# A change to a kernel

A Trainium2 kernel in raw Bass. Each change is traced through the code before it is run; then its result is given, and at the end why.

## The inputs

From the reference program:

~~~python
D_MODEL = 4096
BATCH = 1
SEQ = 256
DEPTH = 1
CHUNK = 64
WINDOW = 128
WIN_CHUNKS = WINDOW // CHUNK
ATTN_HEAD_DIM = 128
ATTN_Q_HEADS = D_MODEL // 256
ATTN_KV_HEADS = ATTN_Q_HEADS // 4
ATTN_WIDTH = ATTN_Q_HEADS * ATTN_HEAD_DIM
KV_WIDTH = ATTN_KV_HEADS * ATTN_HEAD_DIM
HGRN_HEADS = D_MODEL // 256
HGRN_EXPAND = 128
HGRN_HEAD_V = 128
HGRN_WIDTH = HGRN_HEADS * HGRN_EXPAND
HGRN_V_WIDTH = HGRN_HEADS * HGRN_HEAD_V
SPLITS = (ATTN_WIDTH, KV_WIDTH, KV_WIDTH, ATTN_WIDTH,
          HGRN_WIDTH, HGRN_WIDTH, HGRN_V_WIDTH, HGRN_V_WIDTH,
          D_MODEL, D_MODEL)
N_IN = int(sum(SPLITS))
SPLIT_POINTS = tuple(int(p) for p in np.cumsum(SPLITS)[:-1])
EPS = 1e-6
kernel_name = "hybrid_swa_sink_hgrn2_gated_merge"
_drawn_inputs = setup_inputs
def setup_inputs(seed: int = 0) -> dict:
    key = jax.random.key(seed)
    ks = jax.random.split(key, 10)
    f32 = jnp.float32
    x = jax.random.normal(ks[0], (BATCH, SEQ, D_MODEL), f32)
    norm_gain = 1.0 + 0.02 * jax.random.normal(ks[1], (DEPTH, D_MODEL), f32)
    w_in = jax.random.normal(ks[2], (DEPTH, D_MODEL, N_IN), f32) * D_MODEL ** -0.5
    attn_sinks = 0.5 * jax.random.normal(ks[3], (DEPTH, ATTN_Q_HEADS), f32)
    lb_logits = jax.random.normal(ks[4], (DEPTH + 1, HGRN_WIDTH), f32)
    hgrn_norm_gain = 1.0 + 0.02 * jax.random.normal(ks[5], (DEPTH, HGRN_V_WIDTH), f32)
    w_up_attn = jax.random.normal(ks[6], (DEPTH, ATTN_WIDTH, D_MODEL), f32) * ATTN_WIDTH ** -0.5
    w_up_hgrn = jax.random.normal(ks[7], (DEPTH, HGRN_V_WIDTH, D_MODEL), f32) * HGRN_V_WIDTH ** -0.5
    w_out = jax.random.normal(ks[8], (DEPTH, D_MODEL, D_MODEL), f32) * D_MODEL ** -0.5
    final_norm_gain = 1.0 + 0.02 * jax.random.normal(ks[9], (D_MODEL,), f32)
    return {"x": x, "norm_gain": norm_gain, "w_in": w_in, "attn_sinks": attn_sinks,
            "lb_logits": lb_logits, "hgrn_norm_gain": hgrn_norm_gain,
            "w_up_attn": w_up_attn, "w_up_hgrn": w_up_hgrn, "w_out": w_out,
            "final_norm_gain": final_norm_gain}
def setup_inputs(seed=0):
    import zlib
    import numpy as np
    out = dict(_drawn_inputs(seed))
    spreads = {}
    factors = {'norm_gain': 5.871, 'attn_sinks': 8.0, 'hgrn_norm_gain': 8.0, 'final_norm_gain': 2.81}
    for name, (base, spread) in spreads.items():
        noise = np.random.default_rng([zlib.crc32(name.encode()), seed]).standard_normal(out[name].shape)
        drawn = base * np.exp(spread * noise) if base else spread * noise
        out[name] = __import__('jax').numpy.asarray(drawn.astype(out[name].dtype))
    for name, factor in factors.items():
        out[name] = (out[name] * factor).astype(out[name].dtype)
    return out
~~~

## The kernel

This version passes the check below. Parts that the changes do not touch are left out, as marked.

~~~python
from contextlib import ExitStack
import concourse.bass as bass
from concourse import mybir
P = 128
F32 = mybir.dt.float32
F32R = mybir.dt.float32r
U32 = mybir.dt.uint32
ALU = mybir.AluOpType
ACT = mybir.ActivationFunctionType
AX = mybir.AxisListType
AX_X = AX.X
SEQ = 256
# ... lines 13 to 18 left out
GH = 4
# ... lines 20 to 22 left out
BLK = GH * HD
WID = HEADS * HD
UT = WID // P
NB = D // BLK
# ... lines 27 to 32 left out
C_GB = C_GA + D
HALVES = [P // 2 >> i for i in range(7)]
NL = len(HALVES)
INNER = range(1, NL - 1)
L_G = len(INNER)
L_END = L_G + 1
L_X = L_END + 1
SEEN = P + CHUNK
BACK_AT = [P // 2 // m - 1 for m in HALVES]
BACK = list(range(31, -1, -1))
T_LEV = 0
T_DIAG = T_LEV + NL * P // 2
T_AM = T_DIAG + P
T_SCAN = T_AM + P + SEEN
T_ID = T_SCAN + SEQ
T_MEAN = T_ID + P
T_BACK = T_MEAN
T_ALL = T_MEAN + P
X_CUTS = [0, 512, 1536, 2560, D]
SQ = 512
SQ_N = D // SQ
SQ_AT = [4 + 3 * i for i in range(SQ_N)]
FINAL = [0, BLK] + [D - BLK - i * 2 * BLK for i in (2, 1, 0)] + [D]
BY_DVE, BY_ACT = [0, 2, 4], [1, 3]
RING = 4
KEPT = 4
SPLIT = KT - RING - KEPT
WARM = 10
WARM_NEXT = 6
N_HG = GROUPS * 4 * KT
N_KV = N_HG + 2 * KT
N_AT = N_KV + GROUPS * 2 * KT
N_UP = N_AT + 2 * KT
N_UB = N_UP + NB * UT
N_OUT = N_UB + NB * UT
QUADS = 6
SPAN = 5
LEAD = 2
PAIR = [LEAD + SPAN * p + 3 for p in range(QUADS)]
UNITS = LEAD + QUADS * 7
BLOCKS = NB - 1
RAWS = 6
# ... lines 75 to 81 stand in the diff
    return b * UNITS + (k if k < LEAD else LEAD + 7 * ((k - LEAD) // SPAN) + (k - LEAD) % SPAN)
def quad_unit(b, p, i):
    return b * UNITS + LEAD + 7 * p + i
def is_pair(k):
    return k >= LEAD and (k - LEAD) % SPAN >= 3
def spent(b, k):
    if not is_pair(k):
        return plain_unit(b, k) + 1
    p, second = (k - LEAD) // SPAN, (k - LEAD) % SPAN == 4
    return quad_unit(b, p, S_HI if second else S_B11) + 1
LEVEL_ARGS = [22, 23, 24, 25, 26]
SUB = 32
SUBS = P // SUB
HG_TURN = {20: [0], 29: [1], 30: [2, 3], 0: [4], 8: [5, 6, 7], 9: [8, 9, 10], 10: [11, 12, 13], 11: [14, 15]}
B_TURN = {29: [0], 30: [1, 2], 31: [3], 0: [4], 8: [5, 6, 7], 9: [8, 9, 10], 10: [11, 12, 13], 11: [14, 15]}
B_HI_AT = [14, 15, 16, 17]
B_LO_AT = [28, 29, 30, 31]
FIRST_TURN = {17: [0, 1], **{k: [k - 16] for k in range(18, KT)}}
QA_FIRST = {14: [0], 16: [1], 18: [2, 3], 20: [4, 5], 21: [6, 7], 22: [8, 9], 23: [10, 11], 24: [12, 13], 25: [14, 15]}
QA_AT = {10: [0, 1], 11: [2, 3], 12: [4, 5], 14: [6, 7], 15: [8], 16: [9, 10], 17: [11], 19: [12, 13], 20: [14, 15]}
P_AT = {5: [0, 1, 2], 6: [3, 4, 5], 7: [6, 7, 8], 8: [9, 10, 11], 9: [12, 13, 14, 15]}
Y_FROM = 4
MIX_X = {6: 0, 8: 1, 10: 2, 12: 3}
MIX_SUM = {14: 0, 38: 1, 40: 2, 42: 3}
MIX_HI = {44: 0, 45: 1, 46: 2, 47: 3}
MIX_LO = {50: 0, 52: 1, 54: 2, 56: 3}
I_BACK = {14: [0], 16: [1], 20: [2], 31: [3]}
HG_STAGE = 12
HG_COPY = 16
MASK_AT = {13: [0, 1, 2, 3], 17: [4, 5, 6, 7]}
Y_AT = [0, 2] + [GH * (j - 1) for j in range(2, NB)]
def count(base, per=0, it=0):
    def c(k=0, unit=1):
        if isinstance(it, int):
            return (base + per * it + k) // unit
        assert per % unit == 0
        return it * (per // unit) + (base + k) // unit
    return c
def build(nc, x, norm_gain, w_in, attn_sinks, lb_logits, hgrn_norm_gain, w_up_attn, w_up_hgrn,
          w_out, final_norm_gain, tables, out):
    ctx = ExitStack()
    with ctx:
# ... lines 124 to 150 left out
        def at(base, name, shape, dt=F32):
            n = 4
            for s in shape[1:]:
                n *= s
            return nc.alloc_sbuf_tensor_at(name, shape, dt, offset=base), base + n
        a_hi, b1 = at(region_base, "a_hi", [P, UT, SEQ], F32R)
        a_lo, b2 = at(b1, "a_lo", [P, UT, SEQ], F32R)
        b_hi, b3 = at(b2, "b_hi", [P, UT, SEQ], F32R)
        b_lo, _ = at(b3, "b_lo", [P, UT, SEQ], F32R)
        decay, q = at(region_base, "decay", [P, L_X + 1, SEQ])
        at_m, q = at(q, "at_m", [P, TT, P])
        fg, q = at(q, "fg", [P, SEQ])
        kf, q = at(q, "kf", [P, SEQ])
        gl, _ = at(q, "gl", [P, SEQ])
        near, q = at(q, "near", [P, SEQ])
        own_hi, q = at(q, "own_hi", [P, SEQ], F32R)
        own_lo, q = at(q, "own_lo", [P, SEQ], F32R)
        ones, q = at(q, "ones", [P, P], F32R)
        qd, q = at(q, "qd", [P, len(INNER), SEQ // 2])
        cross, q = at(q, "cross", [P, P])
        osq, q = at(q, "osq", [P, TT, P])
        msq, q = at(q, "msq", [P, 8])
        rs, q = at(q, "rs", [P, 8])
        bb, q = at(q, "bb", [P, TT, BLK])
        turn_h, q = at(q, "turn_h", [P, TT, BLK])
        land_h, q = at(q, "land_h", [P, GH, SEQ])
        assert q <= b2
        x_in, q = at(region_base, "x_in", [P, TT, D])
        vrow, q = at(q, "vrow", [80, P])
        lbw, q = at(q, "lbw", [P, 80])
        xr, q = at(region_base, "xr", [P, TT, D])
        fgain, q = at(q, "fgain", [P, D])
        sq_o, q = at(q, "sq_o", [P, BLK])
        raw_g, _ = at(raw_base, "raw_g", [P, RAWS, 2, BLK])
        lo_g, _ = at(raw_base, "lo_g", [P, RAWS, 2, BLK], F32R)
        mixes = []
        q = region_base
        for name in ("sum_e", "dif_f"):
            m_hi, q = at(q, name + "_hi", [P, QUADS, P], F32R)
            m_lo, q = at(q, name + "_lo", [P, QUADS, P], F32R)
            mixes.append((m_hi, m_lo))
        (e_hi, e_lo), (f_hi, f_lo) = mixes
        g_hi, q2 = at(kv_base, "dif_g_hi", [P, QUADS, P], F32R)
        g_lo, _ = at(q2, "dif_g_lo", [P, QUADS, P], F32R)
# ... lines 195 to 200 stand in the diff
        tlo, q = at(q, "tlo", [P, 4, BLK], F32R)
        assert q == q2
        hx2, q = at(q, "hx2", [P, 2, BLK], F32R)
        assert q <= proj_base
        hx3, _ = at(tab_base, "hx3", [P, 2, BLK], F32R)
        proj, _ = at(proj_base, "proj", [P, NB, GH * SEQ])
        kept_hi, q = at(proj_base, "kept_hi", [P, KEPT, BLK], F32R)
        kept_lo, q = at(q, "kept_lo", [P, KEPT, BLK], F32R)
        sq_x, q = at(proj_base, "sq_x", [P, SQ])
        sq_v, q = at(q, "sq_v", [P, SQ])
        warm, q = at(q, "warm", [P, P])
        q = proj_base + 4 * 4 * GH * SEQ
        s_sb, q = at(q, "s_sb", [P, P + SEQ])
        p_t, q = at(q, "p_t", [P, 3, P])
        qw, q = at(q, "qw", [P, SEQ])
        aa, q = at(q, "aa", [P, TT, HD])
        mx, q = at(q, "mx", [P, 8])
        negm, q = at(q, "negm", [P, 8])
        rowsum, q = at(q, "rowsum", [P, 8])
        esink, q = at(q, "esink", [P, 8])
        den, q = at(q, "den", [P, 8])
        rden, q = at(q, "rden", [P, 8])
        turn_a, q = at(q, "turn_a", [P, TT, BLK])
        assert q <= proj_base + 4 * NB * GH * SEQ
        sig_b = k_att[:, :, :].rearrange("p h t -> p (h t)").rearrange("p (t n) -> p t n", t=TT)
        y_row = v_att
        his = [w_hi[:, 0:2, :], w_hi[:, 2:4, :], hx2[:, :, :], hx3[:, :, :]]
        acc = ctx.enter_context(nc.psum_tensor("acc", [P, 2, 2 * BLK], F32))
        lev = ctx.enter_context(nc.psum_tensor("lev", [P, 2 * 512], F32))
        mis = ctx.enter_context(nc.psum_tensor("mis", [P, 512], F32))
        outp = ctx.enter_context(nc.psum_tensor("outp", [P, 512], F32))
        c11, c21, c12, c22 = lev[:, 0:BLK], lev[:, BLK:2 * BLK], mis[:, :], outp[:, :]
        b_p1, b_q6, b_p5, b_p7 = acc[:, 0, 0:BLK], acc[:, 0, BLK:2 * BLK], acc[:, 1, 0:BLK], acc[:, 1, BLK:2 * BLK]
        w_landed = [sem(f"w_landed{i}") for i in range(RING)]
        hi_ready = sem("hi_ready")
        lo_ready = sem("lo_ready")
        pe_done = sem("pe_done")
        tile0_done = sem("tile0_done")
        ident_in, tab_in, vec_in, sink_in = sem("ident_in"), sem("tab_in"), sem("vec_in"), sem("sink_in")
        x_landed = [sem(f"x_landed{i}") for i in range(len(X_CUTS) - 1)]
        eps_set, warm_set = sem("eps_set"), sem("warm_set")
        xsq, xsq_v = sem("xsq"), sem("xsq_v")
        xs_sum, xs_root, xs_rs = sem("xs_sum"), sem("xs_root"), sem("xs_rs")
        x_tr, h_hi_done, h_lo_done = sem("x_tr"), sem("h_hi_done"), sem("h_lo_done")
# ... lines 245 to 265 left out
        g_landed = [sem(f"g_landed{i}") for i in range(RAWS)]
        g_hi_ready, g_lo_ready, unit_done = sem("g_hi_ready"), sem("g_lo_ready"), sem("unit_done")
        t_summed, mix_x_done, mix_summed, mix_hi_done, mix_lo_done = sem("t_summed"), sem("mix_x_done"), sem("mix_summed"), sem("mix_hi_done"), sem("mix_lo_done")
        c_copied, p1_copied, drained, gate_done = sem("c_copied"), sem("p1_copied"), sem("drained"), sem("gate_done")
# ... lines 270 to 292 left out
        def own_table(t, i):
# ... lines 294 to 297 left out
            return blocks.unsqueeze(2).broadcast_to([P, P // 2 // m, m])
# ... lines 299 to 326 left out
        def _(sp):
# ... lines 328 to 374 left out
            def wait_spent(q):
                b, k = q // KT, q % KT
                sp.wait_ge(unit_done, spent(b, k))
                if is_pair(k):
                    sp.wait_ge(t_summed, 4 * (b * QUADS + (k - LEAD) // SPAN + 1))
            gates = w_in_r[:, :, C_GA:C_GA + 2 * D].rearrange("p c (two n) -> p c two n", two=2)
            for j in range(1, NB):
                for k in range(KT):
                    q = (j - 1) * KT + k
                    r = q % RAWS
                    if q >= RAWS:
                        wait_spent(q - RAWS)
                    elif q < RING:
# ... lines 388 to 390 left out
                    sp.dma_start(raw_g[:, r, :, :], gates[:, k, :, j * BLK:(j + 1) * BLK]).then_inc(g_landed[r], 16)
            fgain_rows = final_norm_gain.rearrange("(a d) -> a d", a=1).broadcast_to([P, D])
# ... lines 393 to 396 left out
            for r in range(RING):
                to = (r + SHIFT) % RING
                wait_spent(max(q for q in range(BLOCKS * KT) if q % RAWS == to))
# ... lines 400 to 422 left out
        def _(pe):
# ... lines 424 to 490 left out
            def keep_warm(times):
                for _ in range(times):
# ... lines 493 to 510 left out
            def hgrn_group(n, g, hd, prev_slot, side):
                before = [(i_copied, g), (silu_done, g), (staged, g * 2 + 1), (staged, g * 2 + 2)]
                for b in range(4):
                    free = before[b] if side or b >= 2 else None
                    for k in range(KT):
# ... lines 516 to 521 left out
                        elif b == 0 and k % 2 == 0 and k // 2 + 2 < KT // 2:
# ... lines 523 to 572 left out
            def plain(b, k):
                u, r = plain_unit(b, k), (b * KT + k) % RAWS
# ... lines 575 to 579 left out
                for o, half, tok, _ in meet:
# ... lines 581 to 586 left out
            def products(u, meet, start, stop):
                pe.wait_ge(g_hi_ready, u + 1)
                for o, (l_hi, l_lo), half, _, fresh in meet:
# ... lines 590 to 595 left out
            def quad(b, p):
                k = PAIR[p]
                r1, r2 = (b * KT + k) % RAWS, (b * KT + k + 1) % RAWS
# ... lines 599 to 602 left out
                if p == 0 and b:
                    pe.wait_ge(drained, DRAINS * b)
# ... lines 605 to 610 left out
                products(quad_unit(b, p, S_B11), [(b_p1, a11, 0, lo_g[:, r1, 0, :], True)], start, stop)
                products(quad_unit(b, p, S_T41), [(c21, a22, 0, tlo[:, T4, :], False), (b_p5, d, 1, tlo[:, T1, :], True)], start, stop)
                products(quad_unit(b, p, S_T23), [(b_q6, e, 0, tlo[:, T2, :], True), (b_p7, f, 1, tlo[:, T3, :], True)], start, stop)
# ... lines 614 to 626 left out
            project(count(N_OUT), [(c_copied, 4 * BLOCKS), (drained, DRAINS * BLOCKS)], True)
# ... lines 628 to 654 left out
        def _(act):
            def round_step(n, k, fresh=False, shift=0):
# ... lines 657 to 660 left out
                nc.scalar.activation(w_hi[:, k % RING, :], raw[:, (k // 2 + shift) % RING, k % 2, :], ACT.Copy).then_inc(hi_ready, 1)
            def round_last(n, k):
# ... lines 663 to 666 left out
                elif k >= SPLIT + KEPT:
                    act.wait_ge(pe_done, n(k - RING - KEPT + 1))
                to = kept_hi[:, k - SPLIT, :] if SPLIT <= k < SPLIT + KEPT else w_hi[:, k % RING, :]
                nc.scalar.activation(to, raw[:, (k // 2 + SHIFT) % RING, k % 2, :], ACT.Copy).then_inc(hi_ready, 1)
# ... lines 671 to 677 left out
            def hgrn_epilogue(b, par, n_end, slot, g, first=False):
                if b == 2:
                    act.wait_ge(pe_done, n_end)
                    act.wait_ge(q_turned, g + 1)
                    for t, to in enumerate((rows(slot + 2)[:, 0, :], turn_h[:, 1, :])):
                        m = nc.scalar.activation(to, acc[:, par, t * BLK:(t + 1) * BLK], ACT.Copy, scale=small[:, 8 + t:9 + t])
                    m.then_inc(i_copied, 1)
                elif b == 3:
                    act.wait_ge(pe_done, n_end)
                    scaled(rows(slot + 3), par, ACT.Silu).then_inc(silu_done, 1)
                elif b == 0:
# ... lines 689 to 694 left out
            def hgrn_copy(b, g, slot):
                act.wait_ge(f_turned if b == 0 else q_turned, g + 1)
                nc.scalar.activation(flat(slot + b), land_h[:, :, :].rearrange("p h t -> p (h t)"), ACT.Copy
# ... lines 698 to 706 left out
            def hgrn_side(k, hd, groups, slot, b, last=False):
                if k == 2:
                    act.wait_ge(own_mul, hd(1))
                    nc.scalar.activation(own_hi[:, :], gl[:, :], ACT.Copy).then_inc(own_hi_done, 1)
                if k == 13:
                    act.wait_ge(cross_done, hd(1))
                    nc.scalar.activation(cross[:, :], outp[:, SEQ:SEQ + P], ACT.Copy).then_inc(cross_copied, 1)
# ... lines 714 to 721 left out
                if k == 31 and last:
                    act.wait_ge(bb_tr, b + 1)
                    nc.scalar.activation(b_hi[:, bass.ds(hd(0), 1), :].rearrange("p one t -> p (one t)"), mis[:, 0:SEQ], ACT.Copy,
                                         scale=vec[:, bass.ds(hd(64), 1)]).then_inc(b_hi_done, 1)
            def b_rounded(k, hd):
                if k in B_HI_AT:
                    u = B_HI_AT.index(k)
                    nc.scalar.activation(b_hi[:, bass.ds(hd(u), 1), :].rearrange("p one t -> p (one t)"), land_h[:, u, :], ACT.Copy,
                                         scale=vec[:, bass.ds(hd(u + 64), 1)]).then_inc(b_hi_done, 1)
            def attn_side(k, hd):
# ... lines 732 to 738 left out
                if k == 15:
                    act.wait_ge(aa_tr, hd(1))
                    nc.scalar.activation(a_hi[:, bass.ds(hd(0), 1), :].rearrange("p one t -> p (one t)"), lev[:, 512:512 + SEQ], ACT.Copy
                                         ).then_inc(a_hi_done, 1)
            def attn_load(k, g, qslot, b):
                if k == 12:
                    nc.scalar.activation(qw[:, :], heads(qslot)[:, b, :], ACT.Copy, scale=SCALE).then_inc(qw_done, 1)
# ... lines 746 to 756 left out
            def input_pair(p):
                act.wait_ge(x_tr, p + 1)
                for i in range(2):
                    kt = 2 * p + i
                    m = nc.scalar.activation(h_hi[:, kt, :], spots[p % 4][:, i * SEQ:(i + 1) * SEQ], ACT.Copy, scale=vec[:, kt:kt + 1])
# ... lines 762 to 765 left out
            def hgrn_group(n, hd, g, slot, prev_slot, side, prior=None, first=False):
                for b in range(4):
                    for k in range(KT):
# ... lines 769 to 771 left out
                        if first and b == 0:
# ... lines 773 to 776 left out
                            if k == KT - 4:
                                act.dma_start(sink[:, :], attn_sinks.broadcast_to([P, HEADS])).then_inc(sink_in, 16)
# ... lines 779 to 809 left out
            for b in range(4):
                for k in range(KT):
# ... lines 812 to 816 left out
                    if k == HG_STAGE:
                        if b == 0:
                            hgrn_epilogue(3, 1, n(0), last_set, GROUPS)
                        elif b == 1:
                            act.wait_ge(i_turned, GROUPS)
                            stage(turn_h, 0, n(KT), ACT.Copy)
                        elif b == 2:
                            act.wait_ge(pe_done, n(2 * KT))
                            scaled(v_att, 1, ACT.Copy).then_inc(v_copied, 1)
                        elif b == 3:
                            act.wait_ge(k_turned, 1)
                            stage(turn_h, 0, n(3 * KT), ACT.Copy)
# ... lines 829 to 833 left out
                    elif k >= 16:
                        attn_load(k % 16, 0, 0, 0)
            with hinted(act, GROUPS) as g:
                n = count(N_KV, 2 * KT, g)
                hd = count(-GH, GH, g)
                for b in range(2):
                    for k in range(KT):
# ... lines 841 to 847 left out
                        if k == 7 and b == 1:
                            stage(turn_a, 0, n(KT), ACT.Copy)
                        if k == 25 and b == 1:
                            act.wait_ge(qa_turned, g)
                            nc.scalar.activation(flat((g % 2) * 2), flat(NB - 1), ACT.Copy).then_inc(qa_ready, 1)
# ... lines 853 to 872 left out
            def mix_round(v):
                if v in MIX_HI:
# ... lines 875 to 879 left out
                    nc.scalar.activation(to, mix_x[:, i, :, :], ACT.Copy).then_inc(mix_hi_done, 1)
            def ups(n, v):
                for k in range(UT):
# ... lines 883 to 886 left out
                    if k == 3 and 2 <= v <= NB:
                        act.wait_ge(pe_done, n(0))
                        nc.scalar.activation(flat(v - 1), acc[:, (v - 1) % 2, :], ACT.Copy).then_inc(up_copied, 1)
                    if k == 3 and NB + 2 <= v < 2 * NB - 1:
                        act.wait_ge(pe_done, n(0))
                        nc.scalar.activation(ub[:, v - 1 - NB - 1, :], acc[:, (v - 1) % 2, :], ACT.Copy).then_inc(up_copied, 1)
                    if k == 11 and v == 2 * NB - 1:
                        act.wait_ge(pe_done, n(UT // 2))
                        nc.scalar.activation(ub[:, BLOCKS - 2, :], acc[:, (v - 1) % 2, :], ACT.Copy).then_inc(up_copied, 1)
                    if v >= NB:
                        mix_round((v - NB) * UT + k)
            first_gates(count(N_AT))
            for v in range(2 * NB):
                ups(count(N_UP + v * UT), v)
            def free_hi(u):
                if u == 0:
                    act.wait_ge(pe_done, N_OUT - 2)
                elif u < HIS:
                    act.wait_ge(pe_done, N_OUT)
                else:
                    act.wait_ge(unit_done, u - HIS + 1)
            def round_plain(b, k):
                q, u = b * KT + k, plain_unit(b, k)
                act.wait_ge(g_landed[q % RAWS], (q // RAWS + 1) * 16)
                free_hi(u)
                nc.scalar.activation(his[u % HIS], raw_g[:, q % RAWS, :, :], ACT.Copy).then_inc(g_hi_ready, 1)
            def round_quad(b, p, i):
                u, q = quad_unit(b, p, i), b * KT + PAIR[p]
                if i == S_HI:
                    act.wait_ge(g_landed[(q + 1) % RAWS], ((q + 1) // RAWS + 1) * 16)
                    src, to = raw_g[:, (q + 1) % RAWS, :, :], his[u % HIS]
                elif i == S_B11:
                    act.wait_ge(g_landed[q % RAWS], (q // RAWS + 1) * 16)
                    src, to = raw_g[:, q % RAWS, 0, :], his[u % HIS][:, 0, :]
                else:
                    if i == S_T41:
                        act.wait_ge(t_summed, 4 * (b * QUADS + p + 1))
                    src, to = (tsum[:, 0:2, :] if i == S_T41 else tsum[:, 2:4, :]), his[u % HIS]
                free_hi(u)
                nc.scalar.activation(to, src, ACT.Copy).then_inc(g_hi_ready, 1)
            def keep_x(b):
                act.wait_ge(unit_done, plain_unit(b, KT - 3) + 1)
                act.wait_ge(y_turned, b + 1)
                nc.scalar.activation(gate[:, 1, 1, :], c22, ACT.Copy).then_inc(c_copied, 1)
            def keep_first(b):
                act.wait_ge(unit_done, quad_unit(b, QUADS - 1, S_HI) + 1)
                nc.scalar.activation(gate[:, 0, 0, :], c11, ACT.Copy).then_inc(c_copied, 1)
                nc.scalar.activation(gate[:, 0, 1, :], c12, ACT.Copy).then_inc(c_copied, 1)
            def keep_second(b):
                act.wait_ge(unit_done, quad_unit(b, QUADS - 1, S_T41) + 1)
                nc.scalar.activation(gate[:, 1, 0, :], c21, ACT.Copy).then_inc(c_copied, 1)
                nc.scalar.activation(p1[:, :], b_p1, ACT.Copy).then_inc(p1_copied, 1)
            def gate_sigmoid(b):
                act.wait_ge(drained, DRAINS * (b + 1))
                for t in range(TT):
                    m = nc.scalar.activation(gate[:, t, :, :], gate[:, t, :, :], ACT.Sigmoid, scale=small[:, 8 + t:9 + t])
                m.then_inc(gate_done, 1)
            def y_round(j):
                act.wait_ge(y_turned, j + 1)
                nc.scalar.activation(h_hi[:, j * GH:(j + 1) * GH, :], heads(j), ACT.Copy).then_inc(y_hi_done, 1)
            for b in range(BLOCKS):
                for k in range(LEAD):
                    round_plain(b, k)
                    if b == 0 and k == 0:
                        act.wait_ge(pe_done, N_OUT)
                        nc.scalar.activation(ub[:, BLOCKS - 1, :], acc[:, 1, :], ACT.Copy).then_inc(up_copied, 1)
                    if b and k == 0:
                        keep_first(b - 1)
                    if b and k == 1:
                        keep_second(b - 1)
                for p in range(QUADS):
                    for i in range(3):
                        round_plain(b, LEAD + SPAN * p + i)
                    for i in (S_HI, S_B11, S_T41, S_T23):
                        round_quad(b, p, i)
                        if b and p == 0 and i == S_B11:
                            gate_sigmoid(b - 1)
                    if b == BLOCKS - 1 and p in (3, 4):
                        act.wait_ge(unit_done, plain_unit(b, LEAD + SPAN * (p - 2)) + 1)
                        y_round(2 * (p - 3))
                        act.wait_ge(unit_done, quad_unit(b, p - 2, S_T23) + 1)
                        y_round(2 * (p - 3) + 1)
                keep_x(b)
            def project(n, first, a, last=False):
                for b in range(2):
                    for k in range(KT):
                        if first and b == 0 and k in Y_AT[EARLY_Y:]:
                            y_round(Y_AT.index(k))
                        if first and b == 0 and k in (0, 2):
                            act.wait_ge(unit_done, quad_unit(BLOCKS - 1, QUADS - 1, S_HI if k == 0 else S_B11) + 1)
                        if last and b == 1:
                            round_last(lambda i=0, unit=1: n(KT + i, unit), k)
                        else:
                            round_step(n, b * KT + k, shift=SHIFT)
                        if first and b == 0 and k == 1:
                            keep_first(BLOCKS - 1)
                        if first and b == 0 and k == 2:
# ... lines 984 to 1001 left out
            for t in range(TT):
# ... lines 1003 to 1007 left out
                for i in BY_ACT:
                    cols = slice(FINAL[i], FINAL[i + 1])
                    nc.scalar.activation(xr[:, t, cols], xr[:, t, cols], ACT.Copy, scale=small[:, 4 + t:5 + t]).then_inc(fin_s, 1)
        @block.vector
        def _(dve):
            def rest_step(n, k, shift=0):
                dve.wait_ge(hi_ready, n(k + 1))
                nc.vector.tensor_tensor(w_lo[:, k % RING, :], raw[:, (k // 2 + shift) % RING, k % 2, :],
                                        w_hi[:, k % RING, :].bitcast(F32), ALU.subtract).then_inc(lo_ready, 1)
# ... lines 1017 to 1021 left out
            def hgrn_turn(k, dst, done, places):
                for i in places.get(k, []):
                    m = turn_part(dst, turn_h, i)
                    if i == SUBS * SUBS - 1:
                        m.then_inc(done, 1)
            def rest_last(n, k):
# ... lines 1028 to 1030 left out
                nc.vector.tensor_tensor(lo, raw[:, (k // 2 + SHIFT) % RING, k % 2, :], hi.bitcast(F32), ALU.subtract).then_inc(lo_ready, 1)
            def hgrn_ahead(k, hd, f_count, slot, b):
                if k == 18:
# ... lines 1034 to 1036 left out
                    nc.vector.tensor_scalar(fg[:, :], f, oml[:, bass.ds(hd(0), 1)], lb[:, bass.ds(hd(0), 1)], ALU.mult, ALU.add).then_inc(fg_done, 1)
                    dve.wait_ge(fg_done, hd(1))
                    nc.vector.tensor_scalar(kf[:, 0:P], fg[:, 0:P], -1.0, 1.0, ALU.mult, ALU.add)
                    nc.vector.tensor_scalar(kf[:, P:SEQ], backward(fg[:, :]), -1.0, 1.0, ALU.mult, ALU.add).then_inc(kf_done, 1)
                if k == 21:
                    dve.wait_ge(ln_done, hd(1))
                    nc.vector.tensor_tensor_scan(g_view, tab[:, T_SCAN:T_SCAN + SEQ], gl[:, :], 0.0, ALU.mult, ALU.add).then_inc(g_done, 1)
                if k in LEVEL_ARGS:
# ... lines 1045 to 1050 left out
                    mid = gv[:, :, 1, 0:1].broadcast_to([P, SEQ // (2 * m), m])
                    nc.vector.tensor_tensor(dv[:, :, 0, :], mid, gv[:, :, 0, :], ALU.subtract)
                    last = nc.vector.tensor_tensor(dv[:, :, 1, :], gv[:, :, 1, :], mid, ALU.subtract)
                    if i == 4:
                        last.then_inc(dec_args, 1)
                if k == 28:
                    gv = g_view.rearrange("p (c t) -> p c t", t=CHUNK)
                    end = gv[:, :, CHUNK - 1:CHUNK].broadcast_to([P, CHUNKS, CHUNK])
                    nc.vector.tensor_tensor(decay[:, L_END, :].rearrange("p (c t) -> p c t", t=CHUNK), end, gv,
                                            ALU.subtract).then_inc(dec_args, 1)
            def hgrn_side(k, hd, z_count, slot, b, last=False):
# ... lines 1062 to 1067 left out
                if k == 3:
                    dve.wait_ge(own_hi_done, hd(1))
                    nc.vector.tensor_tensor(own_lo[:, :], gl[:, :], own_hi[:, :].bitcast(F32), ALU.subtract).then_inc(own_lo_done, 1)
# ... lines 1071 to 1131 left out
                if k == 31 and last:
                    dve.wait_ge(b_hi_done, hd(1))
                    hi = b_hi[:, bass.ds(hd(0), 1), :].rearrange("p one t -> p (one t)").bitcast(F32)
                    nc.vector.scalar_tensor_tensor(b_lo[:, bass.ds(hd(0), 1), :].rearrange("p one t -> p (one t)"), mis[:, 0:SEQ],
                                                   vec[:, bass.ds(hd(64), 1)], hi, ALU.mult, ALU.subtract).then_inc(b_lo_done, 1)
# ... lines 1137 to 1141 left out
            def b_rest(k, hd):
                if k in B_LO_AT:
                    u = B_LO_AT.index(k)
                    hi = b_hi[:, bass.ds(hd(u), 1), :].rearrange("p one t -> p (one t)").bitcast(F32)
                    nc.vector.scalar_tensor_tensor(b_lo[:, bass.ds(hd(u), 1), :].rearrange("p one t -> p (one t)"), land_h[:, u, :],
                                                   vec[:, bass.ds(hd(u + 64), 1)], hi, ALU.mult, ALU.subtract).then_inc(b_lo_done, 1)
            def attn_side(k, hd, z_count, zslot, b):
                cuts = (slice(0, P), slice(P + SEQ - SEEN, P + SEQ))
                if k == 1:
                    dve.wait_ge(score_done, hd(1))
                    nc.vector.tensor_tensor(s_sb[:, cuts[0]], lev[:, 0:P], tab[:, T_AM:T_AM + P], ALU.add)
                    nc.vector.tensor_tensor(s_sb[:, cuts[1]], lev[:, P:P + SEEN], tab[:, T_AM + P:T_AM + P + SEEN], ALU.add
# ... lines 1154 to 1171 left out
                if k == max(P_AT) + 1:
                    nc.vector.tensor_tensor(den[:, 0:TT], rowsum[:, 0:TT], esink[:, 0:TT], ALU.add).then_inc(den_done, 1)
# ... lines 1174 to 1183 left out
                if k == 15:
                    dve.wait_ge(a_hi_done, hd(1))
                    hi = a_hi[:, bass.ds(hd(0), 1), :].rearrange("p one t -> p (one t)").bitcast(F32)
                    nc.vector.tensor_tensor(a_lo[:, bass.ds(hd(0), 1), :].rearrange("p one t -> p (one t)"), lev[:, 512:512 + SEQ], hi,
                                            ALU.subtract).then_inc(a_lo_done, 1)
# ... lines 1189 to 1199 left out
            def input_pair(p):
                dve.wait_ge(h_hi_done, p + 1)
                for i in range(2):
                    kt = 2 * p + i
                    m = nc.vector.scalar_tensor_tensor(h_lo[:, kt, :], spots[p % 4][:, i * SEQ:(i + 1) * SEQ], vec[:, kt:kt + 1],
                                                       h_hi[:, kt, :].bitcast(F32), ALU.mult, ALU.subtract)
# ... lines 1206 to 1210 left out
            def lower_bound(k):
                if k == 1:
# ... lines 1213 to 1217 left out
                    nc.vector.tensor_tensor(lbw[:, 0:16], l0, lbw[:, 32:48], ALU.subtract)
                    nc.vector.tensor_tensor(lbw[:, 16:32], l1, lbw[:, 32:48], ALU.subtract).then_inc(lb_chain, 1)
                if k == 8:
                    dve.wait_ge(lb_exp, 1)
                    nc.vector.tensor_tensor(lbw[:, 48:64], lbw[:, 0:16], lbw[:, 16:32], ALU.add).then_inc(lb_chain, 1)
# ... lines 1223 to 1227 left out
                    nc.vector.tensor_scalar(oml[:, :], lb[:, :], -1.0, 1.0, ALU.mult, ALU.add).then_inc(lb_ready, 1)
# ... lines 1229 to 1248 left out
            def hgrn_group(n, hd, g, slot, prev_slot, side, prior=None):
                for b in range(4):
                    for k in range(KT):
# ... lines 1252 to 1265 left out
                        if not side and b == 0:
# ... lines 1267 to 1270 left out
                            if k == KT - 4:
                                dve.wait_ge(xsq, SQ_N)
                                dve.wait_ge(xsq_v, SQ_N)
                                for t in range(TT):
                                    nc.vector.tensor_reduce(small[:, 4 + t:5 + t], sums[:, t, :], AX_X, ALU.add).then_inc(xs_sum, 1)
# ... lines 1276 to 1283 left out
                        if not side and b == 1 and k == 0:
                            dve.wait_ge(h_lo_done, KT // 2)
                            nc.vector.memset(at_m[:, :, :], 0.0)
                            nc.vector.tensor_scalar(ones[:, :], ident, 0.0, 1.0, ALU.mult, ALU.add).then_inc(ones_set, 1)
# ... lines 1288 to 1301 left out
                        elif side:
# ... lines 1303 to 1358 left out
            def mix_step(v):
                if v in MIX_X:
# ... lines 1361 to 1364 left out
                    nc.vector.tensor_tensor(mix_x[:, i, :, :], view(h_hi, first).bitcast(F32), view(h_lo, first).bitcast(F32), ALU.add
                                            ).then_inc(mix_x_done, 1)
                if v in MIX_SUM:
                    i = MIX_SUM[v]
                    x22, x21, x11, x12 = (mix_x[:, c, :, :] for c in range(4))
                    if i == 0:
                        dve.wait_ge(mix_x_done, 4)
                        m = nc.vector.tensor_tensor(x22, x22, x21, ALU.subtract)
                    elif i == 1:
                        dve.wait_ge(mix_summed, 1)
                        m = nc.vector.tensor_tensor(x21, x11, x21, ALU.subtract)
                    elif i == 2:
                        dve.wait_ge(mix_summed, 2)
                        m = nc.vector.tensor_tensor(x11, x11, x22, ALU.add)
                    else:
                        dve.wait_ge(mix_summed, 3)
                        m = nc.vector.tensor_tensor(x12, x12, x11, ALU.subtract)
                    m.then_inc(mix_summed, 1)
                if v in MIX_LO:
                    i = MIX_LO[v]
                    dve.wait_ge(mix_hi_done, i + 1)
                    hi = [t1_of(h_hi, PAIR[0]), f_hi[:, :, :], e_hi[:, :, :], g_hi[:, :, :]][i]
                    lo = [t1_of(h_lo, PAIR[0]), f_lo[:, :, :], e_lo[:, :, :], g_lo[:, :, :]][i]
                    nc.vector.tensor_tensor(lo, mix_x[:, i, :, :], hi.bitcast(F32), ALU.subtract).then_inc(mix_lo_done, 1)
            def ups(n, v):
                for k in range(UT):
                    rest_step(n, k)
                    if v == 1 and k == 3:
                        dve.wait_ge(pe_done, n(0))
                        dve.wait_ge(sig_a_done, 1)
                        nc.vector.tensor_tensor(flat(0), flat(0), acc[:, 0, :], ALU.mult).then_inc(ya_done, 1)
                    if v == NB + 1 and k == 3:
                        add_b(n(0))
                    if v > NB:
                        i = (v - NB - 1) * UT + k - Y_FROM
                        if i == 0:
                            dve.wait_ge(y_done, 1)
                        if 0 <= i < SUBS * SUBS:
                            turn_y(0, y_row, i)
                    if v >= NB:
                        mix_step((v - NB) * UT + k)
            def add_b(n_end):
                dve.wait_ge(pe_done, n_end)
                dve.wait_ge(sig_b_done, 1)
                sb_flat = sig_b[:, :, :].rearrange("p t n -> p (t n)")
                nc.vector.tensor_tensor(sb_flat, sb_flat, acc[:, 0, :], ALU.mult).then_inc(yb_part, 1)
                dve.wait_ge(yb_part, 1)
                dve.wait_ge(ya_done, 1)
                nc.vector.tensor_tensor(y_row[:, :, :].rearrange("p t n -> p (t n)"), flat(0), sb_flat, ALU.add).then_inc(y_done, 1)
            first_gates(count(N_AT))
            for v in range(2 * NB):
                ups(count(N_UP + v * UT), v)
            def rest_plain(b, k):
                u, r = plain_unit(b, k), (b * KT + k) % RAWS
                dve.wait_ge(g_hi_ready, u + 1)
# ... lines 1420 to 1437 stand in the diff
                    m = nc.vector.tensor_tensor(tsum[:, T4, :], tsum[:, T2, :], b21, ALU.add)
                m.then_inc(t_summed, 1)
            def rest_quad(b, p, i):
                u, q = quad_unit(b, p, i), b * KT + PAIR[p]
                dve.wait_ge(g_hi_ready, u + 1)
                if i == S_HI:
                    dve.wait_ge(t_summed, 4 * (b * QUADS + p + 1))
                    r = (q + 1) % RAWS
                    src, to, hi = raw_g[:, r, :, :], lo_g[:, r, :, :], his[u % HIS]
                elif i == S_B11:
                    r = q % RAWS
                    src, to, hi = raw_g[:, r, 0, :], lo_g[:, r, 0, :], his[u % HIS][:, 0, :]
                else:
                    part = slice(0, 2) if i == S_T41 else slice(2, 4)
# ... lines 1452 to 1458 stand in the diff
                    dve.wait_ge(unit_done, quad_unit(b, QUADS - 1, S_T23) + 1)
                    m = nc.vector.tensor_tensor(vv[:, :], b_q6, p1[:, :], ALU.subtract)
                elif i == 1:
                    dve.wait_ge(c_copied, 4 * b + 4)
                    m = nc.vector.tensor_tensor(g11, b_p1, g11, ALU.add)
                elif i == 2:
# ... lines 1465 to 1483 stand in the diff
                up_b = ub[:, b, :].rearrange("p (t n) -> p t n", t=TT)
                if i == 0:
                    dve.wait_ge(gate_done, b + 1)
                    nc.vector.tensor_tensor(gate[:, :, 0, :], gate[:, :, 0, :], up_a, ALU.mult).then_inc(ya_done, 1)
                elif i == 1:
                    nc.vector.tensor_tensor(gate[:, :, 1, :], gate[:, :, 1, :], up_b, ALU.mult).then_inc(yb_part, 1)
                else:
                    dve.wait_ge(ya_done, b + 2)
                    dve.wait_ge(yb_part, b + 2)
                    nc.vector.tensor_tensor(gate[:, :, 0, :], gate[:, :, 0, :], gate[:, :, 1, :], ALU.add).then_inc(y_done, 1)
            def y_rest(j):
                dve.wait_ge(y_hi_done, j + 1)
                nc.vector.tensor_tensor(h_lo[:, j * GH:(j + 1) * GH, :], heads(j),
                                        h_hi[:, j * GH:(j + 1) * GH, :].bitcast(F32), ALU.subtract).then_inc(y_lo_done, 1)
            def turn_gate(b, i):
                if i == 0:
                    dve.wait_ge(y_done, b + 2)
                turn_y(b + 1, gate[:, :, 0, :], i)
            dve.wait_ge(up_copied, 2 * BLOCKS)
            for b in range(BLOCKS):
                for k in range(LEAD):
                    rest_plain(b, k)
                if b:
                    for i in (0, 1, 2):
                        drain(b - 1, i)
                for p in range(QUADS):
# ... lines 1510 to 1519 stand in the diff
                        if b and p == 2 and i == 0:
                            gated(b - 1, 2)
                        if b and (p > 2 or p == 2 and i > 0):
                            first, many = ((i - 1) * 2, 2) if p == 2 else (4 * (p - 2) + (0, 2, 3)[i], (2, 1, 1)[i])
                            for t in range(first, first + many):
# ... lines 1525 to 1531 stand in the diff
                    for i in (S_HI, S_B11, S_T41, S_T23):
                        rest_quad(b, p, i)
                    if b == BLOCKS - 1 and p in (4, 5):
                        y_rest(2 * (p - 4))
                        y_rest(2 * (p - 4) + 1)
            def residual(i, par, n_end):
                cols = bass.ds(i * BLK, BLK)
                for t in range(TT):
                    if t == 0:
                        dve.wait_ge(tile0_done, i + 1)
                    else:
                        dve.wait_ge(pe_done, n_end)
                    came = lev[:, :] if par == 2 else acc[:, par, :]
                    nc.vector.tensor_tensor(xr[:, t, cols], xr[:, t, cols], came[:, t * BLK:(t + 1) * BLK], ALU.add
                                            ).then_inc(res_done, 1)
            def apply_gain(i):
                dve.wait_ge(rsq_done, i * 2 + 2)
                cols = bass.ds(i * BLK, BLK)
                gv = fgain[:, cols].unsqueeze(1).broadcast_to([P, TT, BLK])
                nc.vector.tensor_tensor(xr[:, :, cols], xr[:, :, cols], gv, ALU.mult).then_inc(gained, 1)
            def project(n, first, a, last=False):
                for b in range(2):
                    for k in range(KT):
                        if first and b == 0 and k in Y_AT[EARLY_Y:]:
                            y_rest(Y_AT.index(k))
                        if last and b == 1:
                            rest_last(lambda i=0, unit=1: n(KT + i, unit), k)
                        else:
                            rest_step(n, b * KT + k, shift=SHIFT)
                        if first and b == 0:
                            if 1 <= k <= DRAINS:
                                drain(BLOCKS - 1, k - 1)
                            if k in (11, 12, 13):
                                gated(BLOCKS - 1, k - 11)
                            if 14 <= k < 22:
                                turn_gate(BLOCKS - 1, 2 * (k - 14))
                                turn_gate(BLOCKS - 1, 2 * (k - 14) + 1)
                        if not (first and b == 0):
                            if k == 3:
                                dve.wait_ge(xr_in[(b - 1) % 2], (a(b - 1, 2) + 1) * 32)
                                residual(a(b - 1), 2 if first else (b - 1) % 2, n(b * KT))
# ... lines 1573 to 1581 left out
            for t in range(TT):
# ... lines 1583 to 1586 left out
                nc.vector.tensor_tensor(xr[:, t, last], xr[:, t, last], acc[:, 1, t * BLK:(t + 1) * BLK], ALU.add).then_inc(res_done, 1)
                dve.wait_ge(rsq_done, (NB - 1) * 2 + t + 1)
                nc.vector.tensor_reduce(small[:, t:t + 1], ssq[:, t, :], AX_X, ALU.add).then_inc(fs_sum, 1)
# ... lines 1590 to 1634 left out
~~~

## The check

Each version is built for the chip and then run in the instruction-level simulator with its race detector on. The run must end, and the outputs must be finite and agree with the reference within bounds. A version can fail by a data race, a semaphore race, a deadlock, NaN or inf, wrong values, a read of memory that it has not written, or a refusal by the build. The simulator fills memory that was never written with NaN and refuses most reads of bytes that still belong to an earlier tile.

## Change 1, to the kernel above

~~~diff
--- before.py
+++ after.py
@@ -75,7 +75,7 @@
 HIS = 4
 S_HI, S_B11, S_T41, S_T23 = 3, 4, 5, 6
 T4, T1, T2, T3 = 0, 1, 2, 3
-DRAINS = 8
+DRAINS = 6
 EARLY_Y = 4
 SHIFT = 2
 def plain_unit(b, k):
@@ -195,6 +195,7 @@
         ub, q = at(q, "ub", [P, BLOCKS, TT * BLK])
         mix_x, _ = at(region_base + 20 * 1024, "mix_x", [P, 4, QUADS, P])
         gate, q = at(q, "gate", [P, TT, 2, BLK])
+        p1_vv, _ = at(q, "p1_vv", [P, 2, BLK])
         p1, q = at(q, "p1", [P, BLK])
         vv, q = at(q, "vv", [P, BLK])
         tsum, q2 = at(q, "tsum", [P, 4, BLK])
@@ -1420,18 +1421,18 @@
                 nc.vector.tensor_tensor(lo_g[:, r, :, :], raw_g[:, r, :, :], his[u % HIS].bitcast(F32), ALU.subtract).then_inc(g_lo_ready, 1)
             def sum_tiles(b, p, which):
                 q, gi = b * KT + PAIR[p], b * QUADS + p
-                b11, b12 = raw_g[:, q % RAWS, 0, :], raw_g[:, q % RAWS, 1, :]
                 b21, b22 = raw_g[:, (q + 1) % RAWS, 0, :], raw_g[:, (q + 1) % RAWS, 1, :]
                 if which == T1:
                     dve.wait_ge(g_landed[q % RAWS], (q // RAWS + 1) * 16)
+                    dve.wait_ge(g_landed[(q + 1) % RAWS], ((q + 1) // RAWS + 1) * 16)
                     if gi:
                         dve.wait_ge(unit_done, quad_unit((gi - 1) // QUADS, (gi - 1) % QUADS, S_T23) + 1)
-                    m = nc.vector.tensor_tensor(tsum[:, T1, :], b11, b12, ALU.add)
-                elif which == T3:
-                    dve.wait_ge(g_landed[(q + 1) % RAWS], ((q + 1) // RAWS + 1) * 16)
-                    m = nc.vector.tensor_tensor(tsum[:, T3, :], b12, b22, ALU.add)
-                elif which == T2:
-                    dve.wait_ge(t_summed, 4 * gi + 1)
+                    step = (q + 1) % RAWS - q % RAWS
+                    seconds = raw_g[:, q % RAWS::step, 1, :][:, 0:2, :]
+                    nc.vector.tensor_tensor(tsum[:, T1:T3 + 1:T3 - T1, :], raw_g[:, q % RAWS, :, :], seconds, ALU.add).then_inc(t_summed, 2)
+                    return
+                if which == T2:
+                    dve.wait_ge(t_summed, 4 * gi + 2)
                     m = nc.vector.tensor_tensor(tsum[:, T2, :], tsum[:, T1, :], b22, ALU.add)
                 else:
                     dve.wait_ge(t_summed, 4 * gi + 3)
@@ -1452,7 +1453,7 @@
                     src, to, hi = tsum[:, part, :], tlo[:, part, :], his[u % HIS]
                 nc.vector.tensor_tensor(to, src, hi.bitcast(F32), ALU.subtract).then_inc(g_lo_ready, 1)
             def drain(b, i):
-                g11, g12, g21, g22 = gate[:, 0, 0, :], gate[:, 0, 1, :], gate[:, 1, 0, :], gate[:, 1, 1, :]
+                g11, g21 = gate[:, 0, 0, :], gate[:, 1, 0, :]
                 done = DRAINS * b
                 if i == 0:
                     dve.wait_ge(p1_copied, b + 1)
@@ -1465,19 +1466,15 @@
                     dve.wait_ge(drained, done + 1)
                     m = nc.vector.tensor_tensor(p1[:, :], vv[:, :], b_p7, ALU.subtract)
                 elif i == 3:
-                    dve.wait_ge(drained, done + 1)
-                    m = nc.vector.tensor_tensor(vv[:, :], vv[:, :], b_p5, ALU.subtract)
-                elif i == 4:
                     dve.wait_ge(drained, done + 3)
                     m = nc.vector.tensor_tensor(g21, g21, p1[:, :], ALU.subtract)
-                elif i == 5:
-                    m = nc.vector.tensor_tensor(p1[:, :], p1[:, :], b_p5, ALU.subtract)
-                elif i == 6:
+                elif i == 4:
                     dve.wait_ge(drained, done + 4)
-                    m = nc.vector.tensor_tensor(g12, g12, vv[:, :], ALU.add)
+                    both = b_p5.unsqueeze(1).broadcast_to([P, 2, BLK])
+                    m = nc.vector.tensor_tensor(p1_vv[:, :, :], p1_vv[:, :, :], both, ALU.subtract)
                 else:
-                    dve.wait_ge(drained, done + 6)
-                    m = nc.vector.tensor_tensor(g22, g22, p1[:, :], ALU.add)
+                    dve.wait_ge(drained, done + 5)
+                    m = nc.vector.tensor_tensor(gate[:, ::-1, 1, :], gate[:, ::-1, 1, :], p1_vv[:, :, :], ALU.add)
                 m.then_inc(drained, 1)
             def gated(b, i):
                 up_a = flat(b + 1).rearrange("p (t n) -> p t n", t=TT)
@@ -1510,10 +1507,10 @@
                     for i in range(3):
                         rest_plain(b, LEAD + SPAN * p + i)
                         if b and p == 0 and i == 0:
-                            for d in (3, 4):
+                            for d in (3,):
                                 drain(b - 1, d)
                         if b and p == 0 and i == 1:
-                            for d in (5, 6, 7):
+                            for d in (4, 5):
                                 drain(b - 1, d)
                         if b and p == 1 and i < 2:
                             gated(b - 1, i)
@@ -1525,7 +1522,6 @@
                                 turn_gate(b - 1, t)
                         if i == 1:
                             sum_tiles(b, p, T1)
-                            sum_tiles(b, p, T3)
                         if i == 2:
                             sum_tiles(b, p, T2)
                             sum_tiles(b, p, T4)
~~~

### Trace

1. The diff, in order.
- `DRAINS` 8 becomes 6; users are the semaphore `drained` and the loops over drains.
- New SBUF name `p1_vv` [P, 2, BLK] at the offset where `p1` then `vv` are placed; `q` is not advanced.
- `sum_tiles`: T1 and T3 become one add into `tsum` slots 1 and 3, with `t_summed` +2; T2's wait goes from 4*gi+1 to 4*gi+2.
- `drain`: the `b_p5` subtractions of steps 3 and 5 merge into step 4, the adds into g12 and g22 merge into step 5, waits renumbered.
- Block loop: drain lists (3,4),(5,6,7) become (3,),(4,5); the separate T3 call goes.

2. `DRAINS`. Does every consumer agree with six increments per block? Each `drain` call ends in `m.then_inc(drained, 1)`. For b=1 the loop runs drains 0,1,2 of block 0 after the lead units, 3 at p=0 i=0, and 4,5 at p=0 i=1: six. Block 6 is drained in `project`: `if 1 <= k <= DRAINS: drain(BLOCKS - 1, k - 1)` gives 0..5. The total is 42, which matches `(drained, DRAINS * BLOCKS)`. PE's `pe.wait_ge(drained, DRAINS * b)` and ACT's `DRAINS * (b + 1)` scale too. `done = DRAINS * b` is the local base. All agree.

3. `p1_vv`. `at` returns base plus size, discarded here, so `p1` starts at the same base and takes 512*4 = 2048 bytes; `vv` follows. Thus `p1_vv[:, 0]` is `p1` and `p1_vv[:, 1]` is `vv`, contiguous. No space is added. Their bytes are written by ACT (`p1[:, :], b_p1`) and drains 0 and 2 before drain 4 reads.

4. `sum_tiles`, geometry. PAIR is 5, 10, 15, 20, 25, 30. At b=0, p=0: q=5, q%6=5, (q+1)%6=0, step=-5; `5::-5` names slots 5, 0. At p=1: q=10, slot 4, step 1; `4::1` names 4, 5. At p=5: q=30, slot 0, `0::1` cut to 0, 1. At b=1, p=2: q=47, slot 5, again the wrap. At b=6, p=5: q=222, slot 0. Each time `seconds` is (b12, b22). The first operand is (b11, b12). The output slice `1:4:2` names T1=1 and T3=3. So T1=b11+b12, T3=b12+b22, as before. All three shapes are [P, 2, 512].

5. Is a negative outer step legal? Slot stride is 1024 elements, so -5 slots is -5120 elements, within the 16-bit step field. The Trainium skill's SBUF page says later dims are element steps along the partition, and lists a measured VectorE read with a backward step. Partitions still come from dim 0. Both inputs and the output start at partition 0, so the quadrant hang of VectorE has no ground. The slice handling itself is not printed; as Python slices the indices are valid.

6. `sum_tiles`, waits. Both `g_landed` waits now precede the add. Could the earlier wait for q+1 close a cycle? Formerly T3 was called straight after T1 and waited on the same value, with nothing on DVE between but T1 itself. SP refills slot (q+1)%6 after `wait_spent(q-5)`. For p=1, q-5 is PAIR[0], needing unit S_B11 of quad 0, which PE finishes, and `t_summed` 4; the DVE work behind both is issued earlier. For p=0 of b=1, q-5=32 is plain unit k=0, already rounded. T1's increment is not needed by any load before it. No cycle.

7. `t_summed`. The combined add moves 4*gi to 4*gi+2; T2 waits 4*gi+2 and makes +3; T4 waits +3 and makes +4. ACT, SP and `rest_quad` wait only for multiples of 4. For gi=0: 2, 3, 4; for gi=41: 166, 167, 168. Only DVE increments it, so no different increment meets a wait early. The amount 2 on a compute instruction departs from the usual one: the quick reference says compute semaphores go by 1. The Trainium skill does not say a build refuses other amounts, and the printed lines have no other example. This stays a residual risk for H.

8. Overwriting `tsum`. Slots 1 and 3 are now written together after `unit_done` of the previous quad's S_T23. PE's last products need the hi and lo roundings of `tsum`, so ACT and DVE readers are finished. T3 had relied on the same wait. Ordered.

9. `drain`, arithmetic and hazards. Base d=6b. 0: vv=q6-p1 (d+1). 1: g11 (d+2). 2, after d+1: p1=vv-p7 (d+3). 3, after d+3: g21-=p1 (d+4). 4, after d+4: p1-=p5 and vv-=p5 (d+5). 5, after d+5: `gate[:, ::-1, 1, :]` is (g22, g12), paired with (p1, vv). So g22+=p1 and g12+=vv. Formerly vv-p5 went to g12 and p1-p5 to g22, with g21 taking p1 before p5 left it: the same values. Drain 2 read vv before drain 4 overwrites it, and drain 3 read p1; d+4 covers both.

10. Drain 4's operands: one PSUM tensor (`b_p5`, repeated by a zero step over 512 columns of `acc[:, 1]`), one SBUF tensor, output in SBUF. The PSUM page limits VectorE to one PSUM tensor input; that holds. In-place reads and writes use identical patterns in drains 4 and 5. A two-input fp32 `tensor_tensor` has only the 1x mode, so halves are not run in parallel.

11. PSUM and gate ordering. PE overwrites `b_p5` only after `drained` 6(b+1), reached by drain 5, after drain 4. g12, g22 and g21 are written by ACT under `c_copied`; drain 1 waits `4 * b + 4`, before drains 3 and 5 on the same queue. ACT rewrites `p1` in `keep_second(b)` after `gate_sigmoid(b-1)` has waited for `drained` 6b, so drain 5's reads are finished. The sigmoid waits for drain 5's write as well.

12. Position of drains in the loop. Quad 0 of block b needs drains 4,5, issued at p=0 i=1 after `rest_plain(b, 3)`. PE reaches the quad after unit k=4, whose rounding does not need `drained`. ACT's sigmoid comes after S_B11 rounding of quad 0; DVE's drains precede that rounding. No mutual wait.

13. Weighed: values, semaphores and aliases all close. The riskiest new access is the wrapped, backward `seconds` read together with the +2 increment; the two `g_landed` waits and T2's `4 * gi + 2` close it. What remains is a possible build refusal of a +2 compute increment or of negative slices, with no printed line establishing it. The forecast is a pass.

Verdict before the run: it passes the check (chance of passing: 82 in 100).

### Result

The version read memory that it had not written, or went out of bounds.

~~~text
RuntimeError: Attempt to read data for sbuf tensor p1_vv_87 (id: 62) accessed memory that's potentially conflicting with
  - p1_88 (line 155, 
~~~

## Trying a fix

The message says that a read through `p1_vv_87` (id 62) touches bytes that may conflict with `p1_88`, allocated on line 155, the `return` of `at`; the text is cut there, so `vv` may follow. The new allocation discards its end, so `p1` and `vv` are placed over the same 4096 bytes per partition. ACT's `keep_second` and drains 0 and 2 write only through `p1` and `vv`. Drain 4 is the first reader of `p1_vv[:, :, :]`, which no instruction has written under that name. Step 3 matched the addresses, but the simulator also tracks which tensor owns the bytes. The repair must give writers and readers one tensor. Making `p1` and `vv` views of `p1_vv` at the allocation does so and leaves the merged drains unchanged. No other printed line of the change adds an alias.

~~~diff
--- before.py
+++ after.py
@@ -196,7 +196,6 @@
         mix_x, _ = at(region_base + 20 * 1024, "mix_x", [P, 4, QUADS, P])
         gate, q = at(q, "gate", [P, TT, 2, BLK])
-        p1_vv, _ = at(q, "p1_vv", [P, 2, BLK])
-        p1, q = at(q, "p1", [P, BLK])
-        vv, q = at(q, "vv", [P, BLK])
+        p1_vv, q = at(q, "p1_vv", [P, 2, BLK])
+        p1, vv = p1_vv[:, 0, :], p1_vv[:, 1, :]
         tsum, q2 = at(q, "tsum", [P, 4, BLK])
         tlo, q = at(q, "tlo", [P, 4, BLK], F32R)
~~~

With one tensor over the 4096 bytes, drain 4 reads what ACT and drains 0 and 2 wrote under the same owner. `q` advances as before, so the later offsets and `assert q == q2` hold. Slicing a view again, as in `p1[:, :]`, follows `came[:, ...]` and `his[u % HIS][:, 0, :]`. The remaining risk is a fault hidden until now, in the reversed `gate` slice or the wrapped `seconds`; the waits recounted in the trace cover both, so a pass is likely. Chance of passing: 91 in 100.

The patched version passed the check.

The pass confirms that drains 4 and 5 can read both halves through one tensor, and that the +2 increment and the negative slices get through this check. It does not show a hazard removed: offsets, operands and waits are unchanged, so the patch only quiets the ownership check. The patched version was not run on a chip. It gives up no merged drain, and the printed lines show no further place to mend.

## Why change 1 failed

The deciding rule comes from the message and the stated check: most reads are refused when their bytes still belong to another tensor. Before the change `p1` and `vv` were two disjoint tensors, and each printed drain read them by the names through which ACT and the earlier drains had written them. Joining the two subtractions brought in the third name.

On a chip only addresses count: `dve.wait_ge(drained, done + 4)` follows drains 0 and 2, so the right bytes would be read (not run).

The trace in hindsight. Step 3 went wrong. It saw the overlap correctly, then closed it with "Their bytes are written by ACT ... and drains 0 and 2 before drain 4 reads." That shows the bytes were written, not that they were written under the name that reads them. Each `at` call makes a new tensor through `nc.alloc_sbuf_tensor_at`, and a search for writes to `p1_vv` before drain 4 finds none. The kernel already has second names that make no new allocation: `y_row = v_att`, and `sig_b` built by `rearrange` from `k_att`.

Step 13's "aliases all close" repeats the error. The doubts it kept, the `t_summed` increment of 2 and the negative slices, are unchanged in the patched version, which passed, so neither is a fault for this check. The recounted slots, `t_summed` values and the total of 42 drains hold.

To carry over. When a change allocates a new name over bytes that other names write, check for each read that its bytes were last written through the name that reads them, or through a view of the same tensor; in this simulator, for most reads, live data shared between names has to be views of one tensor.
